# A change to a kernel

A Trainium2 kernel in raw Bass. Each change is traced through the code before it is run; then its result is given, and at the end why.

## The inputs

From the reference program:

~~~python
D_MODEL = 1024
BATCH = 1
SEQ = 256
DEPTH = 2
N_MIXERS = 2
N_MLA_LAYERS = (DEPTH + 1) // 2
N_DIFF_LAYERS = DEPTH // 2
MLA_NOPE = 128
MLA_ROPE = 64
MLA_V = 128
MLA_HEADS = D_MODEL // MLA_V
MLA_Q_LORA = 384
MLA_KV_LORA = 256
MLA_ROPE_THETA = 10000.0
DIFF_HEAD_DIM = 64
DIFF_HEADS = D_MODEL // (2 * DIFF_HEAD_DIM)
DIFF_ROT_DIM = DIFF_HEAD_DIM // 4
ROPE_THETA = 500000.0
D_FF = 4 * D_MODEL
Q_BLOCK = 128
DEEPNORM_ALPHA = (2 * DEPTH) ** 0.25
DEEPNORM_BETA = (8 * DEPTH) ** -0.25
LN_EPS = 1e-5
RMS_EPS = 1e-6
N_MEM = 256
D_MIX = D_MODEL
XA_HEADS = 4
XA_HEAD_DIM = D_MODEL // 16
D_XA = XA_HEADS * XA_HEAD_DIM
D_TOK = D_MIX - D_XA
CONV_WIDTH = 3
ML_HEADS = 4
ML_HEAD_DIM = D_TOK // ML_HEADS
ML_CHUNK = 64
QK_CONV_WIDTH = 4
D_FF_2 = 256 * int(math.ceil(8 * D_MODEL / 3 / 256))
DEEPNORM_ALPHA_2 = (2.0 * DEPTH) ** 0.25
DEEPNORM_BETA_2 = (8.0 * DEPTH) ** -0.25
N_CONV_LAYERS = (DEPTH + 1) // 2
N_MLSTM_LAYERS = DEPTH // 2
D_IN_CONV = 3 * D_TOK + D_XA
def setup_inputs(seed=0):
    out = dict(first_inputs(seed))
    for name, value in second_inputs(seed + 1).items():
        if name != "x":
            out[name + "_2"] = value
    return out
def setup_inputs(seed=0):
    import zlib
    import numpy as np
    out = dict(_drawn_inputs(seed))
    spreads = {}
    factors = {'mla_q_norm': 8.0,
     'mla_kv_norm': 8.0,
     'diff_lambda_q1': 2.986,
     'diff_lambda_q2': 8.0,
     'diff_subln': 8.0,
     'head_norm_g_2': 8.0}
    for name, (base, spread) in spreads.items():
        noise = np.random.default_rng([zlib.crc32(name.encode()), seed]).standard_normal(out[name].shape)
        drawn = base * np.exp(spread * noise) if base else spread * noise
        out[name] = __import__('jax').numpy.asarray(drawn.astype(out[name].dtype))
    for name, factor in factors.items():
        out[name] = (out[name] * factor).astype(out[name].dtype)
    return out
~~~

## The kernel

This version passes the check below. Parts that the changes do not touch are left out, as marked.

~~~python
import math
from contextlib import ExitStack
import numpy as np
import concourse.bass as bass
from concourse import mybir
F32 = mybir.dt.float32
F32R = mybir.dt.float32r
I32 = mybir.dt.int32
ALU = mybir.AluOpType
ACT = mybir.ActivationFunctionType
AX = mybir.AxisListType
P = 128
SLOTS = 6
# ... lines 14 to 20 left out
class Unit:
    def __init__(self, index, src, dims):
        self.index, self.src, self.dims = index, src, dims
        self.slot, self.use = index % SLOTS, index // SLOTS + 1
        self.size = int(np.prod(dims))
        self.dmas = len(src) if type(src) is list else dims[0] if len(dims) == 3 else 1
        self.loaded = 0
def build(nc, a, out):
    S, D = a["x"].shape[1:]
    TT = S // P
    KC = D // P
# ... lines 32 to 35 left out
    KVL = a["mla_kv_norm"].shape[1]
    ROPE = a["mla_w_dkv"].shape[2] - KVL
# ... lines 38 to 42 left out
    XH, XD = 4, D // 16
    DXA = XH * XD
    DTOK = D - DXA
# ... lines 46 to 49 left out
    ALPHA = 4 ** 0.25
# ... lines 51 to 56 left out
    with ctx:
# ... lines 58 to 61 left out
        SLOT = 2 * D
# ... lines 63 to 72 left out
        x = sb("x", [P, TT, D])
        res = sb("res", [P, TT, D])
        gb = sb("gb", [P, 2, D])
# ... lines 76 to 88 left out
        stats = sb("stats", [P, 8, 6])
        mv = sb("mv", [P, 8, 2])
# ... lines 91 to 93 left out
        ps = ctx.enter_context(nc.psum_tensor("ps", [P, 8, 512], F32))
# ... lines 95 to 119 left out
        for name, src in rows:
            COL[name] = at
            n, done = src.shape[0], 0
            while done < n:
                k = min(n - done, P - at % P)
                row_dmas.append((at // P, at % P, src[done:done + k], k))
# ... lines 126 to 130 left out
        par_rows = res[:, 0, 0:PAR_TILES * P].rearrange("p (k n) -> p k n", n=P)
# ... lines 132 to 135 left out
        def units(srcs):
            got = []
            for src, dims in srcs:
                u = Unit(len(order), src, dims)
# ... lines 140 to 151 left out
        class FFN:
            def __init__(self, k, up, gate, down):
                self.k, self.gated = k, gate is not None
# ... lines 155 to 158 left out
                for s in range(self.steps):
                    self.seq += [("G", s), ("U", s)] if self.gated else [("U", s)]
                    if lag <= s < self.steps - TAIL + lag:
                        self.seq.append(("D", s - lag))
                self.seq += [("D", s) for s in range(self.steps - TAIL, self.steps)]
                assert len(self.seq) == len(set(self.seq)) == self.steps * (3 if self.gated else 2)
                got = units([by_rows(down, D, 2)[s] if kind == "D" else
# ... lines 166 to 168 left out
                self.tail = got[-TAIL:]
        uq = a["mla_w_uq"][0].rearrange("(c p) (h e) -> p c h e", p=P, e=NOPE + ROPE)
        ukv = a["mla_w_ukv"][0].rearrange("(c p) (h e) -> p c h e", p=P, e=NOPE + VD)
        mla_u = units(by_rows(a["mla_w_dq"][0], QL, 4) + by_rows(a["mla_w_dkv"][0], KVL + ROPE, 4)
# ... lines 173 to 177 left out
                      + by_rows(a["mla_w_o"][0], D, 2))
# ... lines 179 to 183 left out
        diff_u = units([(qkv[:, c:c + 2, g * D:(g + 1) * D], (2, D))
                        for g in range(2) for c in range(0, KC, 2)]
                       + by_cols(a["diff_w_qkv"][0], [2 * D + 2 * P * g for g in range(4)]))
        mem_u = units([u for l in range(2) for u in by_cols(a["w_kv_mem_2"][l], [0, 2 * P])])
        diff_u += units(by_rows(a["diff_w_o"][0], D, 2))
# ... lines 189 to 192 left out
        conv_o = by_rows(a["w_out_2"][0], D, 2)
# ... lines 194 to 201 left out
        ml_o = by_rows(a["w_out_2"][1], D, 2)
# ... lines 203 to 213 left out
        w_done = [sem(f"w_done{s}") for s in range(SLOTS)]
# ... lines 215 to 219 left out
        def load(sp, u):
            if u.use > 1:
                sp.wait_ge(w_done[u.slot], u.use - 1)
            if type(u.src) is list:
                for lo, hi, src in u.src:
                    sp.dma_start(slot_view(raw, u)[:, :, lo:hi], src).then_inc(w_loaded[u.slot], 16)
            elif u.dmas == 1:
                sp.dma_start(slot_view(raw, u), u.src).then_inc(w_loaded[u.slot], 16)
            else:
                for c in range(u.dmas):
                    sp.dma_start(slot_view(raw, u)[:, c], u.src[:, c]).then_inc(w_loaded[u.slot], 16)
# ... lines 231 to 239 left out
        def split_half(dve, u, k):
            dve.wait_ge(w_hi[u.slot], u.use)
            half = slice(k * u.size // 2, (k + 1) * u.size // 2)
            nc.vector.tensor_tensor(wlo[:, u.slot, half], raw[:, u.slot, half],
                                    whi[:, u.slot, half].bitcast(F32),
# ... lines 245 to 247 left out
        def wait_done(eng, u):
            eng.wait_ge(w_done[u.slot], u.use)
        class Splitter:
            def __init__(self, eng, split):
                self.eng, self.split, self.n = eng, split, 0
            def to(self, i):
# ... lines 254 to 256 left out
            def after(self, u, ahead=AHEAD):
                self.to(u.index + ahead)
            def half(self, u, k):
# ... lines 260 to 269 left out
        dve_step = sem("dve_step")
# ... lines 271 to 275 left out
        acc_bank = sem("acc_bank")
# ... lines 277 to 291 left out
        class Chain:
# ... lines 293 to 298 left out
            def mark(self, ins):
                self.n += 1
                ins.then_inc(self.s, 1)
        def rsqrt(link, y, v, k):
            t = nt[:, 0, 0:k]
            link(nc.vector.tensor_scalar(y.bitcast(I32), v.bitcast(I32), -0.5, RSQRT_SEED,
                                         ALU.mult, ALU.add))
            for _ in range(3):
# ... lines 307 to 309 left out
                link(nc.vector.scalar_tensor_tensor(out=y, in0=t, scalar=1.5, in1=y,
                                                    op0=ALU.add, op1=ALU.mult))
        def product(out_, w, xs, first, last):
            (wh, wlow), (xh, xl) = w, xs
            m = None
            for n, (p, q) in enumerate(((wh, xh), (wh, xl), (wlow, xh))):
                m = nc.tensor.matmul(out_, p, q, start=first and n == 0, stop=last and n == 2,
                                     skip_group_check=True)
            return m
        def w_parts(u, *ix):
            return tuple(slot_view(t, u)[(slice(None), *ix)] for t in (whi, wlo))
        def t_parts(pair, c, lo=0, n=S):
            return tuple(t[:, c, lo:lo + n] for t in pair)
        xt, yt = (xthi, xtlo), (ythi, ytlo)
        def columns_product(pe, u, c0, outs, act_pair=xt, width=P, off=0, kc=KC):
            for j, o in enumerate(outs):
                for c in range(kc):
                    m = product(o, w_parts(u, c, slice(off + j * width, off + (j + 1) * width)),
                                t_parts(act_pair, c0 + c), c == 0, c == kc - 1)
            return m
        def columns_both(u, bank):
            for j in range(2):
                o = ps[:, bank + j, :]
                for c in range(KC):
                    wh, wlow = w_parts(u, c, slice(j * P, (j + 1) * P))
                    nc.tensor.matmul(o.rearrange("p (a n) -> p a n", a=2), wh, xt2[:, :, c, :],
                                     start=c == 0, stop=False, skip_group_check=True)
                    m = nc.tensor.matmul(o[:, S:2 * S], wlow, xthi[:, c, :], start=False,
                                         stop=c == KC - 1, skip_group_check=True)
            return m
        def both_halves(bank, k):
            return ps[:, bank:bank + 2, k * S:(k + 1) * S]
        def rows_product(u, o, t, chunks, lo, hi, first, last, act_pair=xt):
            for c, k in chunks:
# ... lines 344 to 352 stand in the diff
            return ps[:, 4 + c // 2, (c % 2) * S + lo:(c % 2) * S + lo + n]
        def pair(t, b):
            return t[:, 2 * b:2 * b + 2, :].rearrange("p a b -> p (a b)")
        HC = KC // 2
        def turned(n, t, h):
            return 4 * (n + 1) + 2 * t + h + 1
        def turn_bank(n, t, h):
            return 6 + h if n >= 0 else 4 + 2 * t + h
        def turn_view(n, t, h):
            return ps[:, turn_bank(n, t, h), :].rearrange("p (c s) -> p c s", s=P)
        def half_x(tile, t, h):
            return tile[:, h * HC:(h + 1) * HC, t * P:(t + 1) * P]
        def ln_turn(pe, n, t, h):
            if n >= 0:
                pe.wait_ge(ln_x, 4 * n + 2 * t + h + 1)
            for c in range(HC):
                k = h * HC + c
                m = T(ps[:, turn_bank(n, t, h), c * P:(c + 1) * P], x[:, t, k * P:(k + 1) * P])
            m.then_inc(ln_t, 1)
        def ln_high(act, n, t, h):
            act.wait_ge(ln_t, turned(n, t, h))
            nc.scalar.activation(half_x(xthi, t, h), turn_view(n, t, h), ACT.Copy).then_inc(x_hi, 1)
        def ln_low(dve, n, t, h):
            dve.wait_ge(x_hi, turned(n, t, h))
            nc.vector.tensor_tensor(half_x(xtlo, t, h), turn_view(n, t, h),
# ... lines 378 to 396 stand in the diff
            link.mark(nc.vector.tensor_scalar_add(v, mv[:, t, 1:2], LN_EPS))
            link.mark(nc.vector.tensor_scalar(w, mv[:, t, 1:2], LN_EPS, -0.5, ALU.add, ALU.mult))
            dve.wait_ge(link.s, link.n - 1)
            link(nc.vector.tensor_scalar(y.bitcast(I32), v.bitcast(I32), -0.5, RSQRT_SEED,
                                         ALU.mult, ALU.add))
            for _ in range(3):
                link(nc.vector.scalar_tensor_tensor(out=k, in0=y, scalar=w, in1=y, op0=ALU.mult,
                                                    op1=ALU.mult))
                link(nc.vector.scalar_tensor_tensor(out=y, in0=k, scalar=1.5, in1=y,
                                                    op0=ALU.add, op1=ALU.mult))
            if t == 0:
                dve.wait_ge(gb_loaded, 32 * (n + 1))
            for h in range(2):
                half = slice(h * 512, h * 512 + 512)
                link(nc.vector.scalar_tensor_tensor(
                    out=res[:, t, half], in0=res[:, t, half], scalar=mv[:, t, 0:1],
                    in1=gb[:, 0, half], op0=ALU.subtract, op1=ALU.mult))
                nc.vector.scalar_tensor_tensor(
                    out=x[:, t, half], in0=res[:, t, half], scalar=y, in1=gb[:, 1, half],
                    op0=ALU.mult, op1=ALU.add).then_inc(ln_x, 1)
        def ln_gpsimd(pool, n):
            pool.wait_ge(ln_x, 4 * (n + 1))
            load_gb(pool, n + 1)
        def load_gb(pool, n):
            for k, src in enumerate(layer_norm_params(n)):
                pool.dma_start(gb[:, k, :], src.rearrange("(a n) -> a n", a=1).broadcast_to([P, D])) \
                    .then_inc(gb_loaded, 16)
        def tail_tensor(pe, n, tail, ready, src, opens, second=None, early=0, late=False):
            end = len(tail) - 1
            for t in range(TT):
                if t == 1 and second:
                    second()
                pieces = [(j, k) for j in range(2) for k in range(end + 1)]
                if late and t == 0:
                    pieces.remove((0, end))
                    pieces.insert(2 * end - 1, (0, end))
                for j, k in pieces:
                    u = tail[k]
                    if t + j == 0 and k < early:
                        continue
                    if t + j == 0:
                        wait_split(pe, u)
                        ready(k)
                    if t + j == 2 and k == end and n < N_LN - 1:
# ... lines 441 to 461 stand in the diff
                ln_low(dve, n, 1, 1)
        def tail_scalar(act, n, split, upto):
            split.to(upto)
            for t in range(TT if n < N_LN - 1 else 0):
                for h in range(2):
                    ln_high(act, n, t, h)
        HEAD_OF = {}
        def head_tensor(pe, n, head, banks, between):
            k = HEAD_OF[n]
            slots = sorted(u.slot for u in head)
            def weights(tile, c):
                return tile[:, slots[0]:slots[1] + 1:slots[1] - slots[0], c * S:(c + 1) * S]
            wait_split(pe, head[0])
            wait_split(pe, head[1])
            for t in range(TT):
                for c in range(KC):
                    if c % HC == 0:
                        wait_x(pe, n, t, c // HC)
                    if (t, c) == (0, KC - 1):
                        ln_turn(pe, n, 1, 0)
                    if (t, c) == (1, KC - 1):
                        for i, u in enumerate(head):
                            at = slots.index(u.slot) * S
                            product(ps[:, 2 * t, at:at + S], t_parts(xt, c, t * P, P),
                                    w_parts(u, c), False, True).then_inc(w_done[u.slot], 1)
                        continue
                    m = product(ps[:, 2 * t, :].rearrange("p (a n) -> p a n", a=2),
# ... lines 489 to 502 left out
        def head_scalar(act, n, head, split):
            k = HEAD_OF[n]
            for t in range(TT):
# ... lines 506 to 512 left out
                split.to(head[1].index + (1 if t == 0 else 3))
# ... lines 514 to 538 left out
        def ffn_tensor(pe, f):
            base, n = ffn_base[f.k], FFN_LN[f.k]
            def up(kind, s):
# ... lines 542 to 547 left out
                columns_both(u, f_bank(f, kind, s)).then_inc(w_done[u.slot], 1)
# ... lines 549 to 551 left out
            for kind, s in body[1:]:
                if kind != "D":
# ... lines 554 to 558 left out
                for t in range(TT):
                    for j in range(2):
                        if s == 0 and t + j == 2:
                            pe.wait_ge(f_h, base + (1 if f.gated else 2))
                        m = acc_piece(u, t, j, yt, 2 * (s % RING), s == 0, False)
                m.then_inc(w_done[u.slot], 1)
            s0 = f.steps - TAIL
            tail_tensor(pe, n + 1, f.tail, lambda k: pe.wait_ge(f_lo, base + s0 + k + 1),
                        lambda k: (yt, 2 * ((s0 + k) % RING)), False, late=True)
        def ffn_scalar(act, f, split):
# ... lines 569 to 574 left out
            for s in range(f.steps):
# ... lines 576 to 587 left out
                split.to(f.unit["U", s].index + (TAIL if f.gated and s == f.steps - 1 else 2))
# ... lines 589 to 591 left out
                if s >= RING:
                    wait_done(act, f.unit["D", s - RING])
                nc.scalar.activation(h_part(s, 0), f_view(1), ACT.Copy).then_inc(f_hi, 1)
                split.to(min(f.unit["U", s].index + 4, f.tail[0].index + 4))
            tail_scalar(act, n + 1, split, f.tail[0].index + 4)
        def ffn_vector(dve, link, f, split):
            base, n = ffn_base[f.k], FFN_LN[f.k]
            def add(kind, s):
                dve.wait_ge(f_part, summed(f, kind, s))
                nc.vector.tensor_tensor(f_half(2 + (kind == "U" and f.gated)),
                                        f_half(kind == "U" and f.gated),
                                        both_halves(f_bank(f, kind, s), 0),
                                        ALU.add).then_inc(f_sum, 1)
                dve.wait_ge(f_sum, summed(f, kind, s))
            split.to(f.head[1].index + 3)
            for s in range(f.steps):
# ... lines 608 to 610 left out
                if f.gated and not head:
                    add("G", s)
                    split.to(f.unit["U", s].index + (TAIL if s == f.steps - 1 else 2))
                if not head:
                    add("U", s)
# ... lines 616 to 627 left out
                split.to(f.unit["U", s].index + 2)
# ... lines 629 to 631 left out
                split.to(min(f.unit["U", s].index + 4, f.tail[0].index + 3))
            tail_vector(dve, link, n + 1, split, f.tail[-1], f.tail[0].index + 4)
        class Attention:
# ... lines 635 to 654 left out
            def bank(self, kind, h):
                return self.banks[kind][h % self.depth[kind]]
            def s_bank(self, h, m):
                return ps[:, self.bank(0, h) + m, 0:self.width]
            def t_bank(self, h):
                return self.bank(1, h)
            def o_bank(self, h):
                return ps[:, self.bank(2, h), :]
# ... lines 663 to 667 left out
            def tensor_step(self, pe, i, score, result, read, count0=0):
                if i < self.heads:
                    if i >= self.depth[0]:
                        pe.wait_ge(self.exped, 2 * self.maps * (i - self.depth[0] + 1))
                    last = score(i, [self.s_bank(i, m) for m in range(self.maps)])
                    last.then_inc(self.scored, 1)
                h = i - 2
                if 0 <= h < self.heads:
# ... lines 676 to 678 left out
                    for q, k, c in self.blocks:
                        to = self.place[q, k]
                        last = T(ps[:, self.t_bank(h), to:to + P], self.p[:, h % 2, 0, c:c + P])
                    last.then_inc(self.turned, 1)
# ... lines 683 to 693 left out
            def vector_step(self, dve, link, i, normalise, read=None):
                if i < self.heads:
                    dve.wait_ge(self.scored, i + 1)
                    maps = ps[:, self.bank(0, i):self.bank(0, i) + self.maps, :]
                    if self.causal:
                        d = maps[:, :, 0:2 * P].rearrange("p m (a b) -> p m a b", b=P)
                        tri = masks[:, 0:1, :].rearrange("p (m a) b -> p m a b", m=1)
                        link(nc.vector.tensor_tensor(
                            d, d, tri.broadcast_to([P, self.maps, 2, P]), ALU.add))
                    top = self.m_at(i)[:, 0:2 * self.maps].rearrange("p (m t) -> p m t", t=2)
                    for t, (lo, hi) in enumerate(self.rows):
                        nc.vector.tensor_reduce(
                            out=top[:, :, t], in_=maps[:, :, lo:hi], axis=AX.X, op=ALU.max,
# ... lines 707 to 723 left out
            def scalar_step(self, act, i, read):
                if i < self.heads:
# ... lines 726 to 728 left out
                    for m in range(self.maps):
                        for t, (lo, hi) in enumerate(self.rows):
                            k = 2 * m + t
                            nc.scalar.activation(
                                self.p[:, i % 2, m, lo:hi], self.s_bank(i, m)[:, lo:hi], ACT.Exp,
# ... lines 734 to 745 left out
        def scale_rows(link, h, p, r, rows_, done):
            for t, (lo, hi) in enumerate(rows_):
                m = nc.vector.tensor_scalar(p[:, 0, lo:hi], p[:, 0, lo:hi], r[:, t:t + 1], None,
                                            ALU.mult)
                if t == 0:
                    link.mark(m)
# ... lines 752 to 760 left out
        latent = res[:, :, 0:QL + KVL + P]
# ... lines 762 to 776 left out
        def latent_bank(i, lo=0, n=S):
            j = i if i < QC else i - QC + 4
            return ps[:, 4 + j // 2, (j % 2) * S + lo:(j % 2) * S + lo + n]
        def mla_tensor(pe):
# ... lines 781 to 788 left out
            for group, bank0 in ((dq, 0), (dkv, 2)):
                for j, u in enumerate(group):
# ... lines 791 to 798 left out
                    m.then_inc(w_done[u.slot], 1)
                    if u is dq[0]:
                        params_tensor(pe)
                    if u is dkv[0]:
# ... lines 803 to 811 left out
            m.then_inc(w_done[qp.slot], 1)
            pe.wait_ge(par_c, 2)
            turn_latents(range(QC, LC), TT)
            for u, bank in ((qn0, 2), (qn1, 4)):
                wait_split(pe, u)
                for h in range(4):
                    for c in range(QC):
                        m = product(ps[:, bank + h // 2, (h % 2) * S:(h % 2) * S + S],
                                    w_parts(u, c, h), t_parts(xt, c), c == 0, c == QC - 1)
                m.then_inc(w_done[u.slot], 1)
# ... lines 822 to 824 left out
            for h in range(H1):
                if h == 4:
                    pe.wait_ge(m_copied, 2)
                bank = (6 if h < 4 else 2) + (h % 4) // 2
                for c in range(VC):
                    m = product(ps[:, bank, (h % 2) * S:(h % 2) * S + S], w_parts(kn, c, h),
                                t_parts(xt, QC + c), c == 0, c == VC - 1)
            m.then_inc(w_done[kn.slot], 1)
            def values(t, n):
                for c in range(VC):
                    m = product(ps[:, (4, 0)[t] + n, :], t_parts(xt, QC + c, t * P, P),
                                tuple(w.rearrange("p a b -> p (a b)")
                                      for w in w_parts(v, c, slice(4 * n, 4 * n + 4))),
                                c == 0, c == VC - 1)
                if (t, n) == (1, 1):
                    m.then_inc(w_done[v.slot], 1)
# ... lines 841 to 854 left out
            def score(h, banks):
                bank, = banks
                if h == 1:
                    pe.wait_ge(m_copied, 12)
                for q, ks, lo, hi in ((0, 0, 0, P), (1, 1, P, 2 * P), (1, 0, 2 * P, 3 * P)):
                    qs, kk = slice(q * P, q * P + P), slice(ks * P, ks * P + P)
                    nc.tensor.matmul(bank[:, lo:hi], mla_qn[:, h, qs], mla_kn[:, h, kk],
                                     start=True, stop=False, skip_group_check=True)
                    m = nc.tensor.matmul(bank[:, lo:hi], mla_qp[:, h, qs], mla_kp[:, kk],
                                         start=False, stop=True, skip_group_check=True)
                return m
            def result(h, pt, o_):
                if h == 0:
                    pe.wait_ge(m_vcopied, 2 * TT)
                vs = slice(h * VD, (h + 1) * VD)
# ... lines 870 to 875 left out
            for i in range(H1 + 3):
# ... lines 877 to 879 left out
                if H1 <= i < H1 + 2:
# ... lines 881 to 883 left out
                    acc_piece(u, 0, 0, yt, 2 * (i - H1), i == H1, False)
# ... lines 885 to 887 left out
        def y_hi(act, signal, c, src):
            nc.scalar.activation(ythi[:, c, :], src, ACT.Copy).then_inc(signal, 1)
        def y_lo(dve, hi, n, lo, c, src):
            dve.wait_ge(hi, n)
            nc.vector.tensor_tensor(ytlo[:, c, :], src, ythi[:, c, :].bitcast(F32),
                                    ALU.subtract).then_inc(lo, 1)
        def mla_scalar(act, link, split):
# ... lines 895 to 904 left out
            for group, bank, n, k in ((dq, 0, QL, 0), (dkv, 2, KVL, TT)):
                split.after(group[0])
                wait_done(act, group[1])
                for t in range(TT):
                    nc.scalar.activation(res[:, t, 256 * k:256 * k + n], ps[:, bank + t, 0:n], ACT.Square,
# ... lines 910 to 917 left out
            for u, bank, dst in ((qn0, 2, mla_qn[:, 0:4]), (qn1, 4, mla_qn[:, 4:8]),
                                 (kn, 6, mla_kn[:, 0:4]), (kn, 2, mla_kn[:, 4:8])):
                wait_done(act, u)
                for j in range(2):
                    nc.scalar.activation(dst[:, 2 * j:2 * j + 2].rearrange("p a b -> p (a b)"),
                                         ps[:, bank + j, :], ACT.Copy,
                                         scale=1.0 if u is kn else mla_att.scale).then_inc(m_copied, 1)
                if u is not kn:
                    split.after(u, 5 if u is qn1 else AHEAD)
                if u is qn1:
# ... lines 928 to 930 left out
            for j in range(2):
                for k in range(2):
                    r = slice(ROPE * k, ROPE * k + ROPE)
# ... lines 934 to 941 left out
        def rotate(link, src, dst, tables, heads, half, tmp):
            cc, ss = tables
            n = 2 * half
            def every(tb, lo, hi):
                return tb[:, lo:hi].rearrange("p (a b) -> p a b", a=1).broadcast_to([P, heads, hi - lo])
            link.mark(nc.vector.tensor_tensor(tmp[:, :, 0:half], src[:, :, half:n], every(ss, 0, half),
                                              ALU.mult))
            link.mark(nc.vector.tensor_tensor(tmp[:, :, half:n], src[:, :, 0:half],
                                              every(ss, half, n), ALU.mult))
            link(nc.vector.tensor_tensor(dst, src, every(cc, 0, n), ALU.mult))
            return nc.vector.tensor_tensor(dst, dst, tmp, ALU.add)
        def mla_vector(dve, link, split):
            dq, dkv, (qp, qn0, qn1, kn, v), o = mla_u[0:2], mla_u[2:4], mla_u[4:9], mla_u[9:]
            def roots(k, width):
                dve.wait_ge(m_square, TT + k)
                link(nc.vector.tensor_scalar(nt[:, 1, k:k + TT], small[:, k:k + TT], 1.0 / width,
                                             RMS_EPS, ALU.mult, ALU.add))
# ... lines 959 to 976 left out
            for t in range(TT):
                link.mark(nc.vector.tensor_scalar(latent[:, t, QL:QL + KVL], ps[:, 2 + t, 0:KVL],
                                                  rs[:, 2 + t:3 + t], None, ALU.mult))
                src = ps[:, 2 + t, KVL:KVL + ROPE].rearrange("p (a b) -> p a b", a=1)
                kp = latent[:, t, QL + KVL:QL + KVL + P]
                tmp = rope_tmp[:, 0:ROPE].rearrange("p (a b) -> p a b", a=1)
                link(rotate(link, src, kp[:, 0:ROPE].rearrange("p (a b) -> p a b", a=1),
# ... lines 984 to 989 left out
            for t in range(TT):
                src = ps[:, t, :].rearrange("p (h e) -> p h e", e=ROPE)
                dst = qpe[:, t, :].rearrange("p (h e) -> p h e", e=ROPE)
                tmp = rope_tmp.rearrange("p (h e) -> p h e", e=ROPE)
                rotate(link, src, dst, (rope_m[:, t, 0], rope_m[:, t, 1]), H1, ROPE // 2,
# ... lines 995 to 1024 left out
        def mem_scalar_t(act, b):
            act.wait_ge(mem_t, b + 1)
            nc.scalar.activation(pair(ythi, b), ps[:, 4 + b, :], ACT.Copy).then_inc(mem_hi, 1)
        def mem_vector_t(dve, b):
            dve.wait_ge(mem_hi, b + 1)
            nc.vector.tensor_tensor(pair(ytlo, b), ps[:, 4 + b, :], pair(ythi, b).bitcast(F32),
                                    ALU.subtract).then_inc(mem_lo, 1)
        def mem_tensor(pe, i, j):
# ... lines 1033 to 1038 left out
            else:
                m = rows_product(u, o, j, [(c, c) for c in range(KC)], 0, S, True, True, yt)
            if j == 1:
                m.then_inc(w_done[u.slot], 1)
# ... lines 1043 to 1046 left out
        d_tok = A.take(TT, D)
        d_q = A.take(KC, S)
        d_k = A.take(KC, S)
        mem_tok = d_k.rearrange("p c s -> p (c s)").rearrange("p (t d) -> p t d", d=D)
        d_v = res
        d_toks = (d_tok, res)
# ... lines 1053 to 1070 left out
        def diff_tensor(pe):
            q, k, v, o = (diff_u[4 * g:4 * g + 4] for g in range(4))
            def project(u, j, bank0, t, n):
                return rows_product(u, ps[:, bank0 + 2 * t + n, :], t,
                                    [(2 * j + c, c) for c in range(2)], n * 512, n * 512 + 512,
                                    j == 0, j == 3)
            for t in range(TT):
                wait_x(pe, 1, t, 0)
                for j in range(2):
# ... lines 1080 to 1084 left out
                    if t == 1:
                        m.then_inc(w_done[q[j].slot], 1)
# ... lines 1087 to 1090 left out
            for j in range(2, 4):
# ... lines 1092 to 1096 left out
                m.then_inc(w_done[q[j].slot], 1)
# ... lines 1098 to 1100 left out
            def project_all(group, bank0, before_last):
                for j, u in enumerate(group):
# ... lines 1103 to 1108 left out
                    m.then_inc(w_done[u.slot], 1)
# ... lines 1110 to 1118 left out
            def values(g, t):
# ... lines 1120 to 1126 left out
                m = rows_product(u, ps[:, g % 2, t * S:(t + 1) * S], t,
                                 [(c, c) for c in range(KC)], 0, S, True, True)
                if t == 1:
                    m.then_inc(w_done[u.slot], 1)
# ... lines 1131 to 1142 left out
            def score(h, banks):
                if h < 2:
                    pe.wait_ge(d_tc, 6 + 2 * h)
                for q_, k_, lo in ((0, 0, 0), (1, 1, P), (1, 0, 2 * P)):
                    for m_, bank in enumerate(banks):
                        r = slice(DH * m_, DH * m_ + DH)
                        m = nc.tensor.matmul(bank[:, lo:lo + P], d_q[r, h, q_ * P:q_ * P + P],
# ... lines 1150 to 1152 left out
            def result(h, pt, o_):
                pe.wait_ge(d_vc, h // 2 + 1)
                vs = slice(h * P, (h + 1) * P)
# ... lines 1156 to 1161 left out
            def turn_heads(lo, hi, n):
                for t in range(TT):
                    pe.wait_ge(d_on, n + t + 1)
                    for c in range(lo, hi):
# ... lines 1166 to 1185 left out
        def diff_scalar(act, link, split):
# ... lines 1187 to 1213 left out
            def highs(b):
                act.wait_ge(d_ot, b + 1)
                nc.scalar.activation(pair(xthi, b), ps[:, 4 + b, :], ACT.Copy,
# ... lines 1217 to 1246 left out
        def diff_vector(dve, link, split):
            q, k, v, o = (diff_u[4 * g:4 * g + 4] for g in range(4))
            for n, group in enumerate((q, k)):
# ... lines 1250 to 1255 left out
                for t in range(TT):
                    dve.wait_ge(d_copied, TT * n + t + 1)
                    tok = d_toks[n][:, t, :].rearrange("p (h e) -> p h e", e=DH)[:, :, 0:ROT]
                    src = d_src[:, t]
                    link(nc.vector.tensor_copy(src, tok))
                    rotate(link, src, tok, (rope_d[:, t, 0], rope_d[:, t, 1]), 2 * KC, ROT // 2,
                           d_tmp[:, t]).then_inc(d_rot, 1)
            def difference(link_, h, p, r, rows_, done):
                link_(nc.vector.tensor_scalar(small[:, 36:38], r[:, 2:4], lam, None, ALU.mult))
                for t, (lo, hi) in enumerate(rows_):
                    link_.mark(nc.vector.tensor_scalar(p[:, 1, lo:hi], p[:, 1, lo:hi],
                                                       small[:, 36 + t:37 + t], None, ALU.mult))
                dve.wait_ge(link_.s, link_.n)
                for t, (lo, hi) in enumerate(rows_):
                    m = nc.vector.scalar_tensor_tensor(out=p[:, 0, lo:hi], in0=p[:, 0, lo:hi],
                                                       scalar=r[:, t:t + 1], in1=p[:, 1, lo:hi],
                                                       op0=ALU.mult, op1=ALU.add)
                    if t == 0:
                        link_.mark(m)
                m.then_inc(done, 1)
            def rms(lo, hi):
                dve.wait_ge(d_oc, hi)
                dve.wait_ge(d_sq, TT * hi)
                sq = nt[:, 1, TT * lo:TT * hi]
                link(nc.vector.tensor_scalar(sq, sq, 1.0 / P, RMS_EPS, ALU.mult, ALU.add))
                rsqrt(link, rs[:, TT * lo:TT * hi], sq, TT * (hi - lo))
                r = rs[:, TT * lo:TT * hi].rearrange("p (h t e) -> p t h e", t=TT, e=1)
                for t in range(TT):
                    v_ = d_o[:, t, lo * P:hi * P].rearrange("p (h e) -> p h e", e=P)
                    nc.vector.tensor_tensor(v_, v_, r[:, t].broadcast_to([P, hi - lo, P]),
                                            ALU.mult).then_inc(d_on, 1)
            split.after(v[1], 5)
            for i in range(KC + 1):
                d_att.vector_step(dve, link, i, difference)
                if 2 <= i < 8:
                    split.half((mem_u[3], o[0], o[1])[i // 2 - 1], i % 2)
# ... lines 1292 to 1294 left out
            for b in range(BC):
                dve.wait_ge(d_yhi, b + 1)
                nc.vector.scalar_tensor_tensor(out=pair(xtlo, b), in0=ps[:, 4 + b, :],
                                               scalar=small[:, 61:62],
                                               in1=pair(xthi, b).bitcast(F32), op0=ALU.mult,
                                               op1=ALU.subtract).then_inc(d_ylo, 1)
        def cross(name, layer, xq, mem, ylo, count0, banks=None):
# ... lines 1302 to 1305 left out
            def rows_of(h):
                return slice(XD * (h % 2), XD * (h % 2) + XD)
            def score(h, banks):
                bank, = banks
                for t in range(TT):
                    m = nc.tensor.matmul(bank[:, t * S:(t + 1) * S],
# ... lines 1312 to 1360 left out
        def conv_tensor(pe):
            o = conv_u[3 * TRI + 1:]
            def features(i, g):
# ... lines 1364 to 1367 left out
                columns_product(pe, u, 0, [ps[:, c_bank(g), j * S:(j + 1) * S] for j in range(2)]) \
                    .then_inc(w_done[u.slot], 1)
# ... lines 1370 to 1383 left out
        def conv_scalar(act, link, split):
# ... lines 1385 to 1397 left out
            split.to(conv_u[5].index)
# ... lines 1399 to 1402 left out
            split.to(conv_u[6].index)
            high(0)
            cross0_scalar(act, 0)
            split.to(conv_u[7].index)
            gate(1)
            cross0_scalar(act, 1)
            split.to(conv_u[9].index)
            cross0_scalar(act, 2)
            split.to(conv_u[10].index)
            high(1)
            cross0_scalar(act, 3)
            split.to(conv_u[11].index)
            gate(2)
            split.to(conv_u[12].index)
            cross0_scalar(act, 4)
            split.to(conv_u[13].index)
# ... lines 1419 to 1421 left out
        def conv_vector(dve, link, split):
# ... lines 1423 to 1429 left out
            def taps(i):
# ... lines 1431 to 1436 left out
                for w in range(CW):
                    for j in range(2):
# ... lines 1439 to 1442 left out
                        else:
                            m = nc.vector.scalar_tensor_tensor(out=c_s[:, k, j], in0=tap, scalar=weight,
                                                               in1=c_s[:, k, j], op0=ALU.mult,
                                                               op1=ALU.add)
                        link.mark(m)
# ... lines 1448 to 1455 left out
            split.to(conv_u[5].index)
            taps(0)
            split.to(conv_u[6].index)
# ... lines 1459 to 1462 left out
            split.to(conv_u[8].index)
            taps(1)
            cross0_vector(dve, link, 2)
            split.to(conv_u[9].index)
# ... lines 1467 to 1469 left out
            split.to(conv_u[11].index)
            cross0_vector(dve, link, 4)
            split.to(conv_u[13].index)
# ... lines 1473 to 1486 left out
        l_q = res[:, 1, D // 2:].rearrange("p (c s) -> p c s", s=S)
        l_h = res[:, :, :].rearrange("p t d -> p (t d)")[:, 0:TT * DTOK].rearrange(
# ... lines 1489 to 1523 left out
        def head_rows(h):
            got, f = [], h * MD
            while f < (h + 1) * MD:
                n = min(P - f % P, (h + 1) * MD - f)
                got.append((f // P, slice(f % P, f % P + n)))
                f += n
            return got
        def ml_tensor(pe):
            def token_pieces(u, j, t):
                last = u.dims[1]
                for b, (lo, hi) in enumerate(((0, 512), (512, last))):
                    m = rows_product(u, ps[:, 2 * t + b, 0:hi - lo], t,
                                     [(2 * j + c, c) for c in range(2)], lo, hi, j == 0, j == 3)
                return m
            def qk_unit(j, halves=(0, 1)):
# ... lines 1539 to 1547 left out
                if 1 in halves:
                    m.then_inc(w_done[u.slot], 1)
# ... lines 1550 to 1570 left out
            def score(h):
# ... lines 1572 to 1577 left out
                for to, k0, q0 in ((slice(0, S), 0, 0), (slice(S, 3 * P), P, P)):
                    for n, (c, r) in enumerate(pieces):
                        m = nc.tensor.matmul(ps[:, score_bank(h), to], l_qk(TC + c)[r, 0, k0:k0 + P],
# ... lines 1581 to 1600 left out
            for t in range(TT):
                wait_x(pe, 7, t, 0)
                for j in range(2):
                    wait_split(pe, VG[j])
                    m = token_pieces(VG[j], j, t)
                    if t == 1:
                        m.then_inc(w_done[VG[j].slot], 1)
# ... lines 1608 to 1610 left out
            for j in range(2, 4):
# ... lines 1612 to 1615 left out
                m.then_inc(w_done[VG[j].slot], 1)
            wait_split(pe, XQ)
            columns_product(pe, XQ, 0, [ps[:, qk_bank(1), n * S:(n + 1) * S] for n in range(2)]) \
                .then_inc(w_done[XQ.slot], 1)
# ... lines 1620 to 1646 left out
            for j, u in enumerate(OU):
# ... lines 1648 to 1658 left out
                m.then_inc(w_done[u.slot], 1)
# ... lines 1660 to 1665 left out
            for t in range(TT):
                pe.wait_ge(L["l_oc"], t + 1)
                for n in range(2):
                    m = acc_piece(WO[0], t, n, yt, TC, True, False)
                if t == 1:
                    m.then_inc(w_done[WO[0].slot], 1)
# ... lines 1672 to 1677 left out
        def ml_scalar(act, link, split):
# ... lines 1679 to 1692 left out
            def weights(h):
                act.wait_ge(L["l_ed"], h + 1)
                for s, (lo, hi) in enumerate(((0, S), (S, 3 * P))):
                    m = nc.scalar.activation(l_w[:, h % 2, lo:hi], l_w[:, h % 2, lo:hi], ACT.Exp,
# ... lines 1697 to 1767 left out
        def ml_vector(dve, link, split):
            def taps(j):
                dve.wait_ge(L["l_copied"], j + 1)
                for w in range(QW - 2, -1, -1):
                    d = QW - 1 - w
                    for n in range(2):
                        weight = col("qk_conv_w", w * 2 * TC + qk_chunk(j) + n)
                        m = nc.vector.scalar_tensor_tensor(
                            out=l_s[:, j % 2, n, d:], in0=ps[:, qk_bank(j), n * S:(n + 1) * S - d],
                            scalar=weight, in1=l_s[:, j % 2, n, d:], op0=ALU.mult, op1=ALU.add)
# ... lines 1778 to 1783 left out
            def gate(j):
# ... lines 1785 to 1788 left out
                nc.vector.scalar_tensor_tensor(out=q, in0=q, scalar=1.0,
                                               in1=l_s[:, j % 2].rearrange("p a b -> p (a b)"),
                                               op0=ALU.add, op1=ALU.mult).then_inc(L["l_qkd"], 1)
            def masked(h):
# ... lines 1793 to 1797 left out
                nc.vector.tensor_tensor(w_[:, S:3 * P], mask_bank(h)[:, P:S], mtril[:, 0:P],
                                        ALU.add).then_inc(L["l_ed"], 1)
# ... lines 1800 to 1857 left out
            nc.vector.tensor_tensor(rowt[:, 2, :], rowt[:, 2, :], m_, ALU.add).then_inc(L["l_row"], 1)
# ... lines 1859 to 1966 left out
        def start_loads(sp):
            for k, r, src, n in row_dmas:
                sp.dma_start(par_rows[r:r + n, k, :], src).then_inc(row_loaded, 16)
# ... lines 1970 to 2003 left out
        def start_vector(dve, link, split):
# ... lines 2005 to 2012 left out
            nc.vector.tensor_reduce(out=lam_e[:, :], in_=lam_t[:, :, :], axis=AX.X,
                                    op=ALU.add).then_inc(lam_s, 1)
# ... lines 2015 to 2033 left out
            half = ang[:, :, 2, :]
# ... lines 2035 to 2101 left out
        def _(dve):
# ... lines 2103 to 2105 left out
            for n, stage in enumerate(stages):
                if stage in mixers:
                    mixers[stage](dve, link, split)
                    last = mixer_units[stage][-1]
# ... lines 2110 to 2142 left out
~~~

## The check

Each version is built for the chip and then run in the instruction-level simulator with its race detector on. The run must end, and the outputs must be finite and agree with the reference within bounds. A version can fail by a data race, a semaphore race, a deadlock, NaN or inf, wrong values, a read of memory that it has not written, or a refusal by the build. The simulator fills memory that was never written with NaN and refuses most reads of bytes that still belong to an earlier tile.

## Change 1, to the kernel above

~~~diff
--- before.py
+++ after.py
@@ -344,9 +344,9 @@
                 m = product(o, t_parts(act_pair, c, t * P, P), w_parts(u, k, slice(lo, hi)),
                             first and (c, k) == chunks[0], last and (c, k) == chunks[-1])
             return m
-        def acc_piece(u, t, n, pair, chunk0, first, last):
-            return rows_product(u, ps[:, 2 * t + n, :], t, [(chunk0 + c, c) for c in range(2)],
-                                n * 512, n * 512 + 512, first, last, pair)
+        def acc_piece(u, t, n, pair, chunk0, first, last, lo=0, hi=512):
+            return rows_product(u, ps[:, 2 * t + n, lo:hi], t, [(chunk0 + c, c) for c in range(2)],
+                                n * 512 + lo, n * 512 + hi, first, last, pair)
         def T(o, i, n=P):
             return nc.tensor.transpose(o, i, ident[0:i.shape[0], 0:i.shape[0]])
         def tchunk(c, lo=0, n=S):
@@ -378,19 +378,20 @@
                                     half_x(xthi, t, h).bitcast(F32), ALU.subtract).then_inc(x_lo, 1)
         def wait_x(pe, n, t, h):
             pe.wait_ge(x_lo, turned(n, t, h))
-        def ln_residual(dve, link, n, t, j, last_unit):
-            if 2 * t + j < 3:
-                dve.wait_ge(acc_bank, 3 * n + 2 * t + j + 1)
+        LN_PIECES = ((0, 0, 512), (0, 512, D), (1, 0, 512), (1, 512, 768), (1, 768, D))
+        def ln_residual(dve, link, n, k, last_unit):
+            t, lo, hi = LN_PIECES[k]
+            if k < 4:
+                dve.wait_ge(acc_bank, 4 * n + k + 1)
             else:
                 wait_done(dve, last_unit)
-            half = slice(j * 512, j * 512 + 512)
             link(nc.vector.scalar_tensor_tensor(
-                out=res[:, t, half], in0=x[:, t, half], scalar=ALPHA,
-                in1=ps[:, 2 * t + j, :], op0=ALU.mult, op1=ALU.add))
-            link.mark(nc.vector.bn_stats(stats[:, 2 * t + j, :], res[:, t, half]))
+                out=res[:, t, lo:hi], in0=x[:, t, lo:hi], scalar=ALPHA,
+                in1=ps[:, 2 * t + lo // 512, lo % 512:(hi - 1) % 512 + 1], op0=ALU.mult, op1=ALU.add))
+            link.mark(nc.vector.bn_stats(stats[:, k, :], res[:, t, lo:hi]))
         def ln_normal(dve, link, n, t):
             dve.wait_ge(link.s, link.n)
-            link(nc.vector.bn_aggr(mv[:, t, :], stats[:, 2 * t:2 * t + 2, :].rearrange(
+            link(nc.vector.bn_aggr(mv[:, t, :], stats[:, 2 * t:2 + 3 * t, :].rearrange(
                 "p a b -> p (a b)")))
             v, w, k = nt[:, 1, t:t + 1], nt[:, 1, TT + t:TT + t + 1], nt[:, 0, t:t + 1]
             y = rs[:, t:t + 1]
@@ -441,21 +442,26 @@
                         ln_turn(pe, n, 0, 0)
                         ln_turn(pe, n, 0, 1)
                     tiles, chunk0 = src(k)
-                    m = acc_piece(u, t, j, tiles, chunk0, opens and k == 0, k == end)
+                    if t + j == 2 and k == end:
+                        acc_piece(u, t, j, tiles, chunk0, False, True, 0, S).then_inc(acc_bank, 1)
+                        m = acc_piece(u, t, j, tiles, chunk0, False, True, S, 2 * S)
+                    else:
+                        m = acc_piece(u, t, j, tiles, chunk0, opens and k == 0, k == end)
                     if t + j == 2:
                         m.then_inc(w_done[u.slot], 1)
                     elif k == end:
                         m.then_inc(acc_bank, 1)
         def tail_vector(dve, link, n, split, last_unit, upto):
             split.to(upto)
-            ln_residual(dve, link, n, 0, 0, last_unit)
-            ln_residual(dve, link, n, 0, 1, last_unit)
+            ln_residual(dve, link, n, 0, last_unit)
+            ln_residual(dve, link, n, 1, last_unit)
             ln_normal(dve, link, n, 0)
-            ln_residual(dve, link, n, 1, 0, last_unit)
+            ln_residual(dve, link, n, 2, last_unit)
             if n < N_LN - 1:
                 ln_low(dve, n, 0, 0)
                 ln_low(dve, n, 0, 1)
-            ln_residual(dve, link, n, 1, 1, last_unit)
+            ln_residual(dve, link, n, 3, last_unit)
+            ln_residual(dve, link, n, 4, last_unit)
             ln_normal(dve, link, n, 1)
             if n < N_LN - 1:
                 ln_low(dve, n, 1, 0)
~~~

### Trace

1. The diff, in order.
   - `acc_piece` gains `lo=0, hi=512`, which select a column range of bank `2t+n` and of the weight columns.
   - `LN_PIECES` replaces the four half-row pieces by five; the last bank, 3, is read as columns 0:256 and 256:512. The `acc_bank` target becomes `4*n + k + 1`; the stats slot is `k`.
   - `ln_normal` aggregates stats `2*t:2+3*t`.
   - `tail_tensor` splits the last unit's (t, j) = (1, 1) piece in two. The first part increments `acc_bank` and the second `w_done`.
   - `tail_vector` calls pieces 0 to 4.

2. `acc_piece` defaults. Other callers, such as `acc_piece(u, 0, 0, yt, 2 * (i - H1), i == H1, False)`, get `ps[:, 2t+n, 0:512]` and weight columns `n*512` to `n*512+512`, as before. The split calls give bank 3 columns 0:256 with weight columns 512:768, then bank 3 columns 256:512 with weight columns 768:1024. Each output has 256 fp32 columns, inside one bank. Shapes match.

3. Do the `LN_PIECES` indices address the right columns?
   - k=0: bank 0, `0:(511)%512+1`, so 0:512.
   - k=1: bank 1, 0:512.
   - k=2: bank 2, 0:512.
   - k=3: lo=512, hi=768: bank 2+1=3, 0:(767%512)+1, so 0:256.
   - k=4: bank 3, 256:512.

   The matching `res` and `x` slices are 512:768 and 768:1024 of tile 1. Indices hold.

4. Stats. Pieces 0 and 1 write slots 0 and 1, and `2*0:2+0` is 0:2. Pieces 2, 3 and 4 write slots 2, 3 and 4, and `2:5` reads those three. The tile `[P, 8, 6]` has room. The counts are now 512, 256, 256. Would the aggregate weight them equally? Six values per slot have space for counts, but the Trainium skill does not say how this pair of instructions combines them, so no failure follows from the code. Before the aggregate, `dve.wait_ge(link.s, link.n)` covers all three marks.

5. Accumulation. Could the split lose the opening flag? It passes `first=False` at k == end. The originals open with `opens and k == 0`. The FFN tail's insertion at `2 * end - 1` and the printed four-unit projections indicate several units, so k=0 precedes end; the ML tail's exact list is left out. Both parts only add, so neither clears the bank's written bits. Three products times two chunks go into each half, the same sums as before.

6. Semaphore counts. In layer norm n, PE increments `acc_bank` at (0,0,end), (0,1,end), (1,0,end) and after the first part of (1,1,end): four.
   - For n=0, DVE waits for 1, 2, 3, 4.
   - For n=1, it waits for 5, 6, 7, 8.
   - The same pattern continues to the last tail, `N_LN-1`.

   With `late`, (0,end) is inserted before (1,end-1), so the first two keep their order. Only PE increments in the printed lines, in issue order; matmuls complete in program order by the Trainium skill's TensorE page, so increments cannot swap.

7. Could the wait cycle? PE issues `ln_turn(pe, n, 0, 0)` and `(0, 1)` before both parts of the last piece, and DVE performs `ln_low` for tile 0 before piece 3. ACT serves `ln_high` after `ln_t`. PE needs nothing from DVE between the two parts: the second `acc_piece` has no wait before it. `w_done` then releases piece 4. No new cycle appears in these lines.

8. What may run beside piece 3? PE's queue at k=end for (1,1) is
   - six matmuls into `ps[:, 3, 0:256]`, the last with `.then_inc(acc_bank, 1)`;
   - six matmuls into `ps[:, 3, 256:512]`, the last with `w_done`.

   DVE's piece 3 is `dve.wait_ge(acc_bank, 4 * n + 4)`, then a `scalar_tensor_tensor` with `in1=ps[:, 3, 0:256]`. Its wait is met when the first group completes. At that point the second group, on all 128 partitions of the same bank, is only being started. Is there any line that makes PE hold back the second group until DVE has read, or DVE hold until the second group finishes? PE has none between the two calls, and DVE's `wait_done(dve, last_unit)` stands only in the `else` branch, for k=4.

9. Disjoint bytes: does that settle it? No. The Trainium skill's PSUM page says two engines on the same bank and quadrant at once raise `PSUM_COLLISION`, with disjoint columns included, and that guarding must be by bank × quadrant. Both accesses cover quadrants 0 to 3 of bank 3. PE write against DVE read is exactly the measured pair.

10. Could the preceding DVE work always delay piece 3 past the second group? For n < N_LN-1, DVE does `ln_low` on tile 0, which depends on transposes issued before the first part. That makes overlap less certain in time but orders nothing: those transposes' signals precede both parts. For the last layer norm `ln_low` is skipped; DVE goes from piece 2 directly to the wait for piece 3 and can start as the second group streams. The old code read bank 3 only after `w_done`, that is after its last write, and read banks 0 to 2 after their last pieces.

11. Piece 4 beside other work: it waits for `w_done`, which follows the final matmul; its read of bank 3 is therefore ordered after every write of this tail. DVE runs pieces 3 and 4 in sequence. Column ranges of `res` are disjoint, and the later `ln_normal` waits on `link`. That place closes.

12. Weighing. Indices, counts, stats ranges and accumulation trace cleanly. The remaining fault is the unordered sharing of bank 3: DVE reads 0:256 while PE writes 256:512, in every layer norm, with no semaphore between. A detector that works by bytes alone would see no overlap, and that is the residual doubt; the unequal-count aggregate is a lesser one. The forecast is a PSUM bank conflict, reported as a data race, first possible in the first tail.

Verdict before the run: it fails with a data race (chance of passing: 24 in 100).

### Result

The version failed with a data race.

~~~text
PsumBankConflict: PSUM bank conflict (core 0): DVE READ(ps) and the earlier PE WRITE(ps) both use PSUM bank 3, partitions 0-31, and nothing orders them: the earlier instruction is PE instruction #494 and engine DVE is only synchronized with PE instructions through #488.
Prior Instruction I-5808 :  PE Matmult out=[dt.float32@ps_set+1792:[[4096, 128], [1, 256]]] in=[dt.float32r@whi_set+1792:[[12288, 128], [1, 256]], dt.float32r@yt2_set+3968:[[4096, 128], [1, 128]]] start_tensor_calc=False stop_tensor_calc=True tile_size=(128, 128) tile_position=(0, 0)  update:S[w_done0]++1
Current Instruction I-2688 : DVE TensorScalarPtr wait:S[acc_bank]>=4 out=[dt.float32@res_set+1536:[[2048, 128], [1, 256]]] in=[dt.float32@x_set+1536:[[2048, 128], [1, 256]], 1.4142135623730951, dt.float32@ps_set+1536:[[4096, 128], [1, 256]]] op0=AluOpType.mult reverse0=False op1=AluOpType.add reverse1=False apply_transpose=False is_tensor_scalar_addr=False is_scalar_tensor_tensor=True is_tensor_tensor_scan=False negate_second_output=False  update:S[dve_step]++1
~~~

## Why change 1 failed

Another version passed the same check. Against the failing version:

~~~diff
--- before.py
+++ after.py
@@ -344,8 +344,9 @@
                 m = product(o, t_parts(act_pair, c, t * P, P), w_parts(u, k, slice(lo, hi)),
                             first and (c, k) == chunks[0], last and (c, k) == chunks[-1])
             return m
-        def acc_piece(u, t, n, pair, chunk0, first, last, lo=0, hi=512):
-            return rows_product(u, ps[:, 2 * t + n, lo:hi], t, [(chunk0 + c, c) for c in range(2)],
+        def acc_piece(u, t, n, pair, chunk0, first, last, lo=0, hi=512, bank=None):
+            to = ps[:, 2 * t + n, lo:hi] if bank is None else ps[:, bank, 0:hi - lo]
+            return rows_product(u, to, t, [(chunk0 + c, c) for c in range(2)],
                                 n * 512 + lo, n * 512 + hi, first, last, pair)
         def T(o, i, n=P):
             return nc.tensor.transpose(o, i, ident[0:i.shape[0], 0:i.shape[0]])
@@ -378,17 +379,20 @@
                                     half_x(xthi, t, h).bitcast(F32), ALU.subtract).then_inc(x_lo, 1)
         def wait_x(pe, n, t, h):
             pe.wait_ge(x_lo, turned(n, t, h))
-        LN_PIECES = ((0, 0, 512), (0, 512, D), (1, 0, 512), (1, 512, 768), (1, 768, D))
-        def ln_residual(dve, link, n, k, last_unit):
-            t, lo, hi = LN_PIECES[k]
-            if k < 4:
-                dve.wait_ge(acc_bank, 4 * n + k + 1)
-            else:
-                wait_done(dve, last_unit)
+        REST_BANK = 5
+        def ln_residual(dve, link, n, t, j):
+            dve.wait_ge(acc_bank, 4 * n + 2 * t + j + 1)
+            half = slice(j * 512, j * 512 + 512)
+            known = half if 2 * t + j < 3 else slice(512, 512 + S)
             link(nc.vector.scalar_tensor_tensor(
-                out=res[:, t, lo:hi], in0=x[:, t, lo:hi], scalar=ALPHA,
-                in1=ps[:, 2 * t + lo // 512, lo % 512:(hi - 1) % 512 + 1], op0=ALU.mult, op1=ALU.add))
-            link.mark(nc.vector.bn_stats(stats[:, k, :], res[:, t, lo:hi]))
+                out=res[:, t, half], in0=x[:, t, half], scalar=ALPHA,
+                in1=ps[:, 2 * t + j, :], op0=ALU.mult, op1=ALU.add))
+            link.mark(nc.vector.bn_stats(stats[:, 2 * t + j, :], res[:, t, known]))
+        def ln_rest(dve, link, last_unit):
+            wait_done(dve, last_unit)
+            rest = res[:, 1, 512 + S:D]
+            link(nc.vector.tensor_tensor(rest, rest, ps[:, REST_BANK, 0:S], ALU.add))
+            link.mark(nc.vector.bn_stats(stats[:, 4, :], rest))
         def ln_normal(dve, link, n, t):
             dve.wait_ge(link.s, link.n)
             link(nc.vector.bn_aggr(mv[:, t, :], stats[:, 2 * t:2 + 3 * t, :].rearrange(
@@ -442,26 +446,27 @@
                         ln_turn(pe, n, 0, 0)
                         ln_turn(pe, n, 0, 1)
                     tiles, chunk0 = src(k)
-                    if t + j == 2 and k == end:
-                        acc_piece(u, t, j, tiles, chunk0, False, True, 0, S).then_inc(acc_bank, 1)
-                        m = acc_piece(u, t, j, tiles, chunk0, False, True, S, 2 * S)
-                    else:
-                        m = acc_piece(u, t, j, tiles, chunk0, opens and k == 0, k == end)
-                    if t + j == 2:
+                    two = t + j == 2 and k >= end - 1
+                    m = acc_piece(u, t, j, tiles, chunk0, opens and k == 0, k == end,
+                                  hi=S if two else 2 * S)
+                    if k == end:
+                        m.then_inc(acc_bank, 1)
+                    elif t + j == 2 and not two:
                         m.then_inc(w_done[u.slot], 1)
-                    elif k == end:
-                        m.then_inc(acc_bank, 1)
+            for k in (end - 1, end):
+                tiles, chunk0 = src(k)
+                acc_piece(tail[k], 1, 1, tiles, chunk0, k < end, k == end, S, 2 * S, REST_BANK)                     .then_inc(w_done[tail[k].slot], 1)
         def tail_vector(dve, link, n, split, last_unit, upto):
             split.to(upto)
-            ln_residual(dve, link, n, 0, last_unit)
-            ln_residual(dve, link, n, 1, last_unit)
+            ln_residual(dve, link, n, 0, 0)
+            ln_residual(dve, link, n, 0, 1)
             ln_normal(dve, link, n, 0)
-            ln_residual(dve, link, n, 2, last_unit)
+            ln_residual(dve, link, n, 1, 0)
             if n < N_LN - 1:
                 ln_low(dve, n, 0, 0)
                 ln_low(dve, n, 0, 1)
-            ln_residual(dve, link, n, 3, last_unit)
-            ln_residual(dve, link, n, 4, last_unit)
+            ln_residual(dve, link, n, 1, 1)
+            ln_rest(dve, link, last_unit)
             ln_normal(dve, link, n, 1)
             if n < N_LN - 1:
                 ln_low(dve, n, 1, 0)
~~~

The split in `tail_tensor` makes PE signal too early for a shared bank. `acc_piece(u, t, j, tiles, chunk0, False, True, 0, S).then_inc(acc_bank, 1)` is followed at once by the second `acc_piece` into columns 256:512 of bank 3. DVE's piece k=3 waits only for `acc_bank` at 4*0+3+1 = 4, then reads columns 0:256 of bank 3.

The message shows this: PE writes `ps_set+1792` and DVE reads `ps_set+1536`, with 1536 = 3*512. DVE is synchronized through PE #488, and the named write is #494; the gap of six is the second group's three products times two chunks. Of DVE's five pieces, only piece 4 waits for its `w_done0` increment.

The deciding rule comes from the message and the Trainium skill's PSUM page: two engines may not touch one bank and quadrant unordered, disjoint columns included. That page measured such pairs raising `PSUM_COLLISION`, with colliding reads mostly returning wrong data, so the values on a chip could be wrong if the two overlap (not run).

The repair cures it. The last two units' columns 256:512 go to `REST_BANK = 5`, so bank 3 gets no write in that tail after its `acc_bank` increment. `ln_rest` adds bank 5 after `wait_done(dve, last_unit)`. The first kernel was protected because the only read of bank 3 in its `ln_residual` waited for `w_done`.

The trace in hindsight. Steps 8 and 9 decided it: the two groups of six matmuls, the wait met after the first group, and the bank × quadrant rule. The message's #488 and #494 agree with the count of six, and `acc_bank` >= 4 places it in the first tail, as step 12 forecast. Step 12's doubt about a detector by bytes alone is settled: the checker reports bank 3, partitions 0-31, for disjoint columns. Step 4's doubt about unequal counts is answered for the simulator, since the passing version also aggregates counts of 512, 256 and 256 over `stats[:, 2 * t:2 + 3 * t, :]`. Step 5's number of tail units rested partly on left-out lines.

To carry over. When an accumulation into one PSUM bank is split so that another engine can read the first columns early, check whether TensorE still writes other columns of that bank and quadrant after the signal; disjoint columns do not make the read safe.
